# A change to a kernel

A Trainium2 kernel in raw Bass for eight cores. Each change is traced through the code before it is run; then its result is given, and at the end why.

## The inputs

From the reference program:

~~~python
D_MODEL = 2048
BATCH = 16
SEQ = 256
DEPTH = 1
DEC_BATCH = 2
DEC_SEQ = 1024
GRID_W = 64
N_DIR = 2
A_W = D_MODEL // 2
B_W = D_MODEL - A_W
DK_A = 128
DV_A = 128
H_A = A_W // DV_A
DV_B = 256
DK_B = DV_B // 2
H_B = B_W // DV_B
CONV_W = 3
CHUNK = 64
FFN = 4 * D_MODEL
EPS = 1e-6
SPLIT_SIZES = (3 * A_W, A_W, N_DIR * H_A, N_DIR * H_A,
               H_B * DK_B, H_B * DK_B, B_W, B_W, N_DIR * H_B, N_DIR * H_B)
PROJ_W = sum(SPLIT_SIZES)
def setup_inputs(seed: int = 0) -> dict:
    key = jax.random.key(seed)
    ks = jax.random.split(key, 32)
    nrm = jax.random.normal
    d = D_MODEL
    dt = jnp.exp(jax.random.uniform(ks[17], (DEPTH, N_DIR, H_A), minval=np.log(1e-3), maxval=np.log(1e-1)))
    return {
        'x_prompt': nrm(ks[0], (BATCH, SEQ, d), jnp.float32),
        'x_sample': nrm(ks[1], (DEC_BATCH, DEC_SEQ, d), jnp.float32),
        'state_delta': 0.05 * nrm(ks[2], (DEC_BATCH, DEPTH, N_DIR, H_A, DK_A, DV_A), jnp.float32),
        'state_mlstm_C': 0.1 * nrm(ks[3], (DEC_BATCH, DEPTH, N_DIR, H_B, DK_B, DV_B), jnp.float32),
        'state_mlstm_n': 0.1 * nrm(ks[4], (DEC_BATCH, DEPTH, N_DIR, H_B, DK_B), jnp.float32),
        'state_mlstm_m': 0.5 * nrm(ks[5], (DEC_BATCH, DEPTH, N_DIR, H_B), jnp.float32),
        'c': nrm(ks[6], (DEC_BATCH, d), jnp.float32),
        'c_ctx': nrm(ks[7], (d,), jnp.float32),
        'w_ada': 0.5 * d ** -0.5 * nrm(ks[8], (DEPTH, d, 6 * d), jnp.float32),
        'b_ada': 0.01 * nrm(ks[9], (DEPTH, 6 * d), jnp.float32),
        'norm_mix_pre': 1.0 + 0.05 * nrm(ks[10], (DEPTH, d), jnp.float32),
        'norm_mix_post': 1.0 + 0.05 * nrm(ks[11], (DEPTH, d), jnp.float32),
        'norm_ffn_pre': 1.0 + 0.05 * nrm(ks[12], (DEPTH, d), jnp.float32),
        'norm_ffn_post': 1.0 + 0.05 * nrm(ks[13], (DEPTH, d), jnp.float32),
        'w_in': d ** -0.5 * nrm(ks[14], (DEPTH, d, PROJ_W), jnp.float32),
        'conv_w': CONV_W ** -0.5 * nrm(ks[15], (DEPTH, 3 * A_W, CONV_W), jnp.float32),
        'a_log': jnp.log(jax.random.uniform(ks[16], (DEPTH, N_DIR, H_A), minval=1.0, maxval=16.0)),
        'dt_bias': dt + jnp.log(-jnp.expm1(-dt)),
        'norm_a': 1.0 + 0.05 * nrm(ks[18], (DEPTH, DV_A), jnp.float32),
        'mlstm_ibias': -1.0 + 0.1 * nrm(ks[19], (DEPTH, N_DIR, H_B), jnp.float32),
        'mlstm_fbias': jax.random.uniform(ks[20], (DEPTH, N_DIR, H_B), minval=3.0, maxval=6.0),
        'norm_b': 1.0 + 0.05 * nrm(ks[21], (DEPTH, DV_B), jnp.float32),
        'w_out': d ** -0.5 * nrm(ks[22], (DEPTH, d, d), jnp.float32),
        'w_ffn1': d ** -0.5 * nrm(ks[23], (DEPTH, d, FFN), jnp.float32),
        'w_ffn2': FFN ** -0.5 * nrm(ks[24], (DEPTH, FFN, d), jnp.float32),
    }
~~~

## The kernel

This version passes the check below. Parts that the changes do not touch are left out, as marked.

~~~python
import numpy as np
import concourse.bass as bass
import concourse.mybir as mybir
from concourse.bass_utils import run_bass_kernel_spmd
F32 = mybir.dt.float32
BF16 = mybir.dt.bfloat16
F32R = mybir.dt.float32r
AF = mybir.ActivationFunctionType
ALU = mybir.AluOpType
AX = mybir.AxisListType
D = 2048
KC = 16
NT = 1280
NE = 512
NO = NT - NE
NTILE = NT // 128
HOFF, HLEN = [0, 512], [512, 256]
FFN = 8192
EPS = 1e-6
BIG = 30000.0
NCORES = 8
NR = 5
QSC = float(128 ** -0.5)
NA = 64
NU = 96
CNAMES = ['ident', 'trif', 'trib', 'onesl', 'onesr', 'maskf', 'maskb', 'm01f', 'm01b']
P_COND, P_BADA, P_NRM, P_CW, P_NAB, P_FLG, P_GP, P_SM, P_MR, NPRM = 0, 32, 128, 192, 264, 267, 269, 317, 325, 328
LANE = [[0, 1, 2, 3, 4, 5, 6, 7], [8, 9, 7, 6, 5, 4, 9, 8]]
# ... lines 29 to 50 left out
def parts(kind):
    return [(512, 1024), (1024, 1280)] if kind in ('q', 'g', 'bq', 'bo0', 'bo1') else [(0, 512), (512, 1024), (1024, 1280)]
def in_row(kinds, h):
    g, at = [], 0
    for kind in kinds:
        for p, (c0, c1) in enumerate(parts(kind)):
            g.append((at // 8, at % 8, 'f%d' % (len(g) % 2), (kind, h, p)))
            at += (c1 - c0) // 128
    return g
# ... lines 60 to 81 left out
def count_fill():
    n = {'f0': 0, 'f1': 0, 'f2': 0}
    pos, bank = {}, {}
    for it in range(-1, 13):
        for s, u, b, g in fill_of(it):
            pos[g] = n[b]
            bank[g] = b
            n[b] += 1
    return pos, bank
FPOS, FBANK = count_fill()
ADA1 = 32
COL = {'q': (0, 1), 'k': (8, 1), 'v': (16, 1), 'g': (24, 1), 'bq': (32, 1), 'bk': (36, 1),
       'bv0': (40, 2), 'bv1': (41, 2), 'bo0': (48, 2), 'bo1': (49, 2)}
def steps_of(g):
    c0, c1 = parts(g[0])[g[2]]
    return (c1 - c0) // 128
def ends():
    e = {}
    for it in range(-1, 11):
        for s, u, b, g in fill_of(it):
            if g[0] in COL:
                at = 8 * (8 * it + s) + u + steps_of(g)
                e.setdefault((at // 8, at % 8), []).append(g)
    return e
ENDED = ends()
def last_uses():
    w = [('out', c, 0, (0,)) for c in range(16)] + [('out', c, 0, (1,)) for c in range(16)]
    w += [('w1', c, 0, (0,)) for c in range(8)]
    for c in range(8, 32):
        w.append(('w1', c, 0, (0, 1)))
        if c % 3 == 1:
            w.append(('w1', c // 3 - 3, 0, (1,)))
    w += [('w2', c, q, (0, 1)) for c in range(16) for q in (1, 0)]
    w += [('w1', c, 0, (0, 1)) for c in range(32, 64)]
    w += [('w2', c, q, (0, 1)) for c in range(14) for q in (2, 3)]
    return w + [('w2', c, q, (p,)) for p in (0, 1) for c in (14, 15) for q in (2, 3)]
LUSE = last_uses()
# ... lines 119 to 137 left out
WL = weight_order()
WI = {k: i for i, (k, at) in enumerate(WL)}
# ... lines 140 to 157 left out
WDONE = used_up()
def build():
    nc = bass.Bass("TRN2", target_bir_lowering=False)
    cat, offs = make_consts()
    NCF = cat.shape[1]
    def din(name, shape):
        return nc.dram_tensor(name, list(shape), F32, kind="ExternalInput").ap()
    def dout(name, shape):
        return nc.dram_tensor(name, list(shape), F32, kind="ExternalOutput").ap()
# ... lines 167 to 177 left out
    st_m = dout("st_m", [8, 5])
    scr_t = nc.dram_tensor("scr_fm", [32, NT], F32)
    scr = scr_t.ap()
    SEMS = {}
    def sem(name):
        if name not in SEMS:
            SEMS[name] = nc.alloc_semaphore(name=name)
        return SEMS[name]
    def sb(name, shape, dtype):
        return nc.alloc_sbuf_tensor(name, list(shape), dtype)
    scopes = []
    def sbs(name, shape, dtype):
        g = nc.sbuf_tensor(name, list(shape), dtype)
        h = g.__enter__()
        scopes[-1].append(g)
        return h
    def close_scope():
        for g in reversed(scopes.pop()):
            g.__exit__(None, None, None)
    PR = sb("prmt", [128, NPRM], F32)
    ONESB = sb("onesb", [128, 128], BF16)
    IDB = sb("identb", [128, 128], BF16)
    EPSC = sb("epsc", [128, 2], F32)
    WB = [sb("wb%d" % i, [128, 16, 128], BF16) for i in range(NR)]
# ... lines 202 to 209 left out
    CF = sbs("cf", [128, NCF], F32)
    hT = sbs("hT", [128, KC, NT], BF16)
    NFL = sbs("nfl", [128, 1], F32)
    CWF = sbs("cwf", [128, 2, 24], F32)
    EM0 = sbs("em0", [128, 8], F32)
    EMF = sbs("emf", [128, 40], F32)
    negA = sbs("negA", [128, 16], F32)
    EG = sbs("eg", [128, NTILE, 2, 24], F32)
    DS = sbs("ds", [128, NTILE, 104], F32)
    OSS = sbs("oss", [128, 6], F32)
    JNK = sbs("jnk", [128, 2, 256], BF16)
    scopes.append([])
    X = sbs("x", [128, KC, NT], F32)
    SQX = [sbs("sqx%d" % i, [128, NT], BF16) for i in range(2)]
    RVX = sbs("rvx", [128, NT], F32)
    close_scope()
    scopes.append([])
    GR = [sbs("graw%d" % i, [128, NO], BF16) for i in range(3)]
    OO = [sbs("oo%d" % i, [128, 6, 128], F32) for i in range(2)]
    OS = sbs("osum", [128, 6, 128], F32)
    STG = [sbs("stg%d" % i, [128, 2, 128], F32) for i in range(2)]
    CIN = [sbs("cin%d" % i, [128, 2, 257], F32) for i in range(2)]
    scopes.append([])
    RAW = [sbs("raw%d" % i, [128, NT], F32) for i in range(2)]
    Y3 = [sbs("ycv%d" % i, [128, NT], F32) for i in range(3)]
    VSB = sbs("vsb", [128, NT], BF16)
    QN = [sbs("qn0", [128, NO], BF16), None]
    KN = [sbs("kn0", [128, NT], BF16), None]
    scopes.append([])
    TZ = sbs("tz", [128, NTILE, 40], F32)
    TG = sbs("tg", [128, NTILE, 40], F32)
    GL = sbs("gl", [128, NTILE, 24], F32)
    LI = sbs("li", [128, NTILE, 8], F32)
    LBT = sbs("lbt", [128, NTILE, 2, 8], F32)
    CS = sbs("cs", [128, NTILE, 24], F32)
    TOT = sbs("tot", [128, NTILE, 2, 24], F32)
    TRX = sbs("trx", [128, NTILE, 72], F32)
    FM = sbs("fm", [32, NT], F32)
    LFT = sbs("lft", [8, NT], F32)
    LIT = sbs("lit", [8, NT], F32)
    CUM = sbs("cum", [8, NT], F32)
    VMX = sbs("vmx", [8, NT], F32)
    ONE8 = sbs("one8", [8, 256], F32)
    MX4 = sbs("mx4", [8, 5], F32)
    MF = sbs("mf", [8, 5], F32)
    EMS = sbs("ems", [8, 5], F32)
    XD = sbs("xd", [8, 8, 5], F32)
    sbs("behind_x", [128, 1280], F32)
    GW = sbs("gw", [128, KC, 48], BF16)
    close_scope()
    SA = [sbs("sa%d" % d, [128, 128], F32) for d in range(2)]
    SAb = [sbs("sab%d" % d, [128, 128], BF16) for d in range(2)]
    UU = [sbs("uu%d" % i, [128, 2, 128], F32) for i in range(2)]
    WT = [sbs("wt%d" % i, [128, 2, 128], BF16) for i in range(2)]
    ATT = [sbs("att%d" % i, [128, 2, 128], BF16) for i in range(3)]
    QG = [sbs("qg%d" % i, [128, 2, 128], BF16) for i in range(3)]
    KD = [sbs("kd%d" % i, [128, 2, 128], BF16) for i in range(3)]
    VN = [sbs("vn%d" % d, [128, 128], BF16) for d in range(2)]
    BC = [sbs("bc%d" % i, [128, 2, 2, 128], F32) for i in range(2)]
    GE = [sbs("ge%d" % i, [128, 2, 4, 128], F32) for i in range(2)]
    KQ = sbs("kkqk", [128, 2, 2, 128], F32)
    MLR = [sbs("mlr%d" % i, [128, 3, 2, 128], F32) for i in range(2)]
    CQP = [sbs("cqp%d" % i, [128, 2, 2, 128], F32) for i in range(2)]
    CHR = [sbs("chr%d" % i, [128, 2, 128], F32) for i in range(2)]
    TTB = sbs("ttb", [128, 2, 128], BF16)
    KBG = [sbs("kbg%d" % i, [128, 2, 128], BF16) for i in range(2)]
    VB = [sbs("vbt%d" % i, [128, 2, 128], BF16) for i in range(2)]
    SD = [sbs("sd%d" % i, [128, 2, 128], F32) for i in range(2)]
    QN[1] = sbs("qn1", [128, NO], BF16)
    KN[1] = sbs("kn1", [128, NT], BF16)
    KT = [sbs("kt%d" % i, [128, NTILE, 128], BF16) for i in range(2)]
    VT = [sbs("vt%d" % i, [128, NTILE, 128], BF16) for i in range(2)]
    close_scope()
    scopes.append([])
    QB = [None, None]
    KBB = [None, None]
    OG = [None, None]
    KTB = [None, None]
    VE = [None, None]
    KBF = sbs("kbf", [128, NT], F32)
    VBR = sbs("vbr", [128, 2, NT], BF16)
    for i in range(2):
        if i == 1:
            HB = [sbs("hb%d" % j, [128, 6, 256], F32) for j in range(2)]
# ... lines 294 to 298 left out
    HS = sbs("hs", [128, 6, 256], F32)
    DW = [sbs("dw%d" % i, [128, 2, 128], BF16) for i in range(2)]
    KP = [sbs("kp%d" % i, [128, 2, 128], BF16) for i in range(2)]
    TM = [sbs("tm%d" % d, [128, 2], F32) for d in range(2)]
    CN = [sbs("cn%d" % d, [128, 257], F32) for d in range(2)]
    CNb = [sbs("cnb%d" % d, [128, 264], BF16) for d in range(2)]
    STGB = [sbs("stgb%d" % i, [128, 2, 257], F32) for i in range(2)]
# ... lines 306 to 310 left out
    FT = sbs("ft", [128, KC, NO], F32)
    RTB = sbs("rtb", [128, 32, NO], BF16)
    RV = [sbs("rv%d" % p, [128, HLEN[p]], F32) for p in range(2)]
    SQT = [sbs("sqt%d" % i, [128, 512], BF16) for i in range(2)]
    RL = [sbs("rl%d" % i, [128, 512], F32) for i in range(2)]
    RLH = [sbs("rlh%d" % i, [128, 512], F32) for i in range(2)]
    close_scope()
    H2 = yT
    PS = {n: nc.alloc_psum_tensor("ps_" + n, [128, 512], F32)
          for n in ('f0', 'f1', 'f2', 'k', 'i', 'j', 's0', 's1')}
    PSD = [PS['s0'], PS['s1']]
    PDC = [PS['i'], PS['j']]
    def cf(name):
        o, n = offs[name]
        return CF[:, o:o + n]
    def par(c0, n=1):
        return PR[:, c0:c0 + n]
    def wb(i):
        return WB[i % NR]
    def rvt(h):
        return RAW[3 * h % 2]
    def sqb(h):
        return RAW[(3 * h + 1) % 2][:].bitcast(BF16)
    def par2(c0, n):
        return PR[:, c0:c0 + n].unsqueeze(2).to_broadcast([128, n, 2])
    def pcol(c0, c1, k):
        return PR[:, c0:c1].unsqueeze(1).to_broadcast([128, k, c1 - c0])
    def tiles(m):
        return (LANE[0][m % 8], LANE[1][m % 8])
    def dirs(m):
        return (0, 0 if m % 8 < 2 else 1)
    def lanes_out(m):
        return (1,) if m % 8 < 4 else (0, 1)
    def outs(d, c):
        return c if d == 1 else 8 * (c // 16) + max(0, c % 16 - 8)
    def own(t, k=1):
        return slice((t - 4) * 128, (t - 4 + k) * 128)
    def opart(p):
        return slice(HOFF[p], HOFF[p] + HLEN[p])
    def evacuated(e, g):
        e.wait_ge(sem(FBANK[g] + '_fr'), FPOS[g] + 1)
    MO = [offs['maskf'][0], offs['maskb'][0]]
    MASKS = CF[:, MO[0]:MO[0] + 768].rearrange("p (d m n) -> p d m n", d=2, m=3)
    GPS = PS['s0'][:, 0:480].rearrange("p (t n) -> p t n", t=NTILE)
    GTR = ['i', 'j', 'f2']
    ADAB = ['k', 's0', 's1', 'f2']
    def sp_first(e):
        e.dma_start(PR[:], prm).then_inc(sem('prm'), 16)
        for q in range(4):
            e.dma_start(X[:, 4 * q:4 * q + 4, :], xT[512 * q:512 * q + 512, :].rearrange("(k p) n -> p k n", p=128)
                        ).then_inc(sem('x%d' % q), 16)
        e.dma_start(CF[:], cst).then_inc(sem('cst'), 16)
    def pool_first(e):
        e.memset(ONESB[:], 1.0)
        e.memset(EPSC[:, 0:1], EPS)
        e.memset(EPSC[:, 1:2], 1.0).then_inc(sem('cons'), 1)
        for i in range(ADA1 + NR):
            if i >= NR:
                e.wait_ge(sem(WDONE[i - NR][0]), WDONE[i - NR][1])
            (kind, c), at = WL[i]
            e.dma_start(wb(i)[:].rearrange("p k n -> p (k n)"), wsrc[kind][c]).then_inc(sem('w%d' % (i % NR)), 16)
            if i == 24:
                e.dma_start(GW[:].rearrange("p k n -> p (k n)"), w_gate).then_inc(sem('gw'), 16)
# ... lines 374 to 421 left out
    def dve_first(e):
# ... lines 423 to 432 left out
        e.wait_ge(sem('cst'), 16)
        e.tensor_copy(IDB[:], cf('ident')).then_inc(sem('idb'), 1)
        e.wait_ge(sem('nega'), 1)
        e.tensor_scalar(negA[:], negA[:], -1.0, None, ALU.mult).then_inc(sem('nega2'), 1)
# ... lines 437 to 453 left out
    def sp_gates(e):
        e.wait_ge(sem('fm'), 3)
        e.dma_start(scr, FM[:]).then_inc(sem('scr'), 16)
        e.wait_ge(sem('mf'), 1)
        e.dma_start(st_m, MF[:]).then_inc(sem('st_m'), 16)
    def pe_gates(e, n, u):
        if (n, u) == (-8, 5):
# ... lines 461 to 479 left out
    def act_gates(e, n, u):
# ... lines 481 to 484 left out
        if (n, u) == (-7, 2):
            e.wait_ge(sem('g_tr'), 1)
            e.activation(FM[:, 0:512], PS['i'][0:32, :], AF.Copy).then_inc(sem('fm'), 1)
            e.activation(FM[:, 512:1024], PS['j'][0:32, :], AF.Copy).then_inc(sem('fm'), 1)
            e.activation(FM[:, 1024:1280], PS['f2'][0:32, 0:256], AF.Copy).then_inc(sem('fm'), 1)
            e.wait_ge(sem('ds'), 1)
            e.activation(EG[:].rearrange("p t c n -> p (t c n)"), TOT[:].rearrange("p t c n -> p (t c n)"), AF.Exp)
# ... lines 492 to 494 left out
            e.activation(DS[:, :, 64:88], DS[:, :, 64:88], AF.Exp)
            e.activation(DS[:, :, 96:104], DS[:, :, 96:104], AF.Exp).then_inc(sem('dse'), 1)
        if (n, u) == (-6, 2):
            e.wait_ge(sem('mf'), 1)
            e.activation(EMS[:], MF[:], AF.Exp, scale=-1.0).then_inc(sem('ems'), 1)
    def dve_gates(e, n, u):
        if (n, u) == (-8, 0):
# ... lines 502 to 509 left out
            e.scalar_tensor_tensor(TZ[:, :, 32:40], GPS[:, :, 40:48], -1.0, pcol(P_GP + 40, P_GP + 48, NTILE),
                                   ALU.mult, ALU.subtract).then_inc(sem('tz'), 1)
        if (n, u) == (-8, 3):
            e.wait_ge(sem('tg'), 3)
# ... lines 514 to 519 left out
        if (n, u) == (-8, 6):
# ... lines 521 to 541 left out
            e.tensor_tensor(DS[:, :, 16:32], CS[:, :, 0:16], LBT[:].rearrange("p t d n -> p t (d n)"), ALU.add)
            e.tensor_tensor(DS[:, :, 80:88], LI[:], CS[:, :, 16:24], ALU.subtract).then_inc(sem('ds0'), 1)
            e.wait_ge(sem('ds0'), 1)
            e.wait_ge(sem('cs'), 2)
# ... lines 546 to 581 left out
        if (n, u) == (-5, 4):
            e.wait_ge(sem('g_em'), 1)
            e.tensor_copy(EMF[:], PS['k'][:, 0:40]).then_inc(sem('emf'), 1)
    SLOTS = range(-8, 102)
    WAT = {}
    for i in range(ADA1 + NR, len(WL)):
        WAT.setdefault(WL[i - NR][1], []).append(i)
    SILU = {(3, 4): ('k', 0), (3, 5): ('q', 0), (3, 6): ('g', 0), (3, 7): ('v', 0), (4, 0): ('g', 1)}
    CWI = [1, 0, 2]
    CONV = {(1, 3): (0, 0), (1, 4): (0, 1), (1, 5): (0, 2), (2, 1): (1, 0), (2, 2): (1, 1), (2, 3): (1, 2),
            (3, 3): (2, 0), (3, 4): (2, 1), (3, 5): (2, 2)}
    FILL = {}
# ... lines 594 to 596 left out
    def sp_mix(e):
        sp_gates(e)
        e.wait_ge(sem('scr'), 16)
        e.wait_ge(sem('dse'), 1)
        for n in SLOTS:
            m = n + 1
            if 0 <= m < NA:
                h = m // 8
                if m >= 2:
                    e.wait_ge(sem('ga'), m - 1)
                    e.wait_ge(sem('geb'), m - 1)
                for d in range(2):
                    src = bass.AP(scr_t, (16 * dirs(m)[d] + 8 + h) * NT + tiles(m)[d] * 128, [[0, 128], [-8 * NT, 2], [1, 128]])
                    e.dma_start(BC[m % 2][:, d], src).then_inc(sem('bc%d' % (m % 2)), 16)
            if -4 <= n < 60 and n % 8 == 4:
                h = n // 8 + 1
                if h >= 2:
                    for d in range(2):
                        e.wait_ge(sem('sd%d' % d), 16 * (h - 2) + 2 + 4 * d)
                e.dma_start(SD[h % 2][:], sdelta[:, h].rearrange("d p n -> p d n")).then_inc(sem('sdl%d' % (h % 2)), 16)
            if 60 <= n < 92 and n % 8 == 4:
                b = n // 8 - 7
                if b >= 2:
# ... lines 620 to 635 left out
    def pool_mix(e):
        for n in SLOTS:
            it, s = n // 8, n % 8
            h = it + 1
            for u in range(8):
# ... lines 641 to 647 left out
                    e.wait_ge(sem('slu'), 3 * h + 2)
                    e.tensor_tensor(sqb(h)[:, 0:NO], Y3[1][:, NE:NT], Y3[1][:, NE:NT], ALU.mult).then_inc(sem('sq'), 1)
                if 0 <= n < NA and u == 3:
                    p = n % 2
                    if n >= 2:
                        e.wait_ge(sem('j_ev'), 6 * (n - 2) + 1)
                    e.wait_ge(sem('kq_sb'), n + 1)
                    e.wait_ge(sem('gea'), n + 1)
                    e.tensor_tensor(MLR[p][:, 0].bitcast(F32R), KQ[:, 0], GE[p][:, :, 0, :], ALU.mult).then_inc(sem('m'), 1)
                    e.tensor_tensor(MLR[p][:, 1].bitcast(F32R), KQ[:, 0], GE[p][:, :, 1, :], ALU.mult)
                    idb = cf('ident').unsqueeze(1).to_broadcast([128, 2, 128])
                    e.tensor_tensor(MLR[p][:, 2].bitcast(F32R), idb, MLR[p][:, 0], ALU.subtract
                                    )._wait_ge(sem('m'), n + 1).then_inc(sem('mlr'), 1)
                if 0 <= n < NA and u == 5:
                    hh, ts = n // 8, tiles(n)
                    if n >= 3:
                        e.wait_ge(sem('kv0'), 2 * (n - 2))
                        e.wait_ge(sem('kv1'), 2 * (n - 2))
                    e.wait_ge(sem('geb'), n + 1)
                    e.wait_ge(sem('qn'), hh + 1)
                    for d in lanes_out(n):
                        ins = e.tensor_tensor(QG[n % 3][:, d, :], QN[hh % 2][:, own(ts[d])], GE[n % 2][:, d, 3, :], ALU.mult)
                    ins.then_inc(sem('qg'), 1)
                for i in WAT.get((n, u), []):
# ... lines 672 to 763 left out
    def pe_mix(e):
        e.wait_ge(sem('idb'), 1)
        e.wait_ge(sem('mod1'), 4)
        for n in SLOTS:
            if n == -2:
                e.wait_ge(sem('emf'), 1)
                e.wait_ge(sem('dse'), 1)
                e.wait_ge(sem('scr'), 16)
                e.wait_ge(sem('st_m'), 16)
            for u in range(8):
                pe_gates(e, n, u)
                m, ci = n - 2, u // 4
                if 0 <= m < NA and u % 4 == 0:
                    c = 2 * m + ci
                    if ci == 0:
                        e.wait_ge(sem('j_ev'), 6 * m + 6)
                    for d in range(2):
                        e.wait_ge(sem('sd%d' % d), c + 1)
                        e.matmul(PSD[d][:, 0:128], WT[m % 2][:, d, :], SAb[d][:], start=True, stop=True
                                 ).then_inc(sem('ws%d' % d), 1)
                if 0 <= m < NA and u % 4 == 2:
                    c = 2 * m + ci
                    if ci == 0:
                        e.wait_ge(sem('qg'), m + 1)
                        e.wait_ge(sem('ak'), m + 1)
                    for d in range(2):
                        ch = ci if dirs(m)[d] == 0 else 1 - ci
# ... lines 791 to 816 left out
                                 ).then_inc(sem('dc%d' % d), 1)
                m, k = n - 1, u + 1
                if 0 <= m < NA and k <= 6:
                    p = m % 2
                    if k == 1:
                        e.wait_ge(sem('mlr'), m + 1)
                        if m >= 1:
                            e.wait_ge(sem('i_ev'), 6 * m)
                        P, Q = MLR[p][:, 0], MLR[p][:, 1]
                    else:
                        e.wait_ge(sem('i_ev'), 6 * m + k - 1)
                        P, Q = CQP[(k - 1) % 2][:, 1], CQP[(k - 1) % 2][:, 0]
                    R = MLR[p][:, 2] if k == 2 else CHR[(k - 1) % 2][:]
# ... lines 830 to 839 left out
                    if k >= 2:
                        if k > 2 or m >= 1:
                            e.wait_ge(sem('j_ev'), 6 * m + k - 2)
                        for d in range(2):
                            ins = e.matmul(PS['j'][:, d * 128:d * 128 + 128], Q[:, d, :].bitcast(F32R), R[:, d, :].bitcast(F32R),
                                           start=True, stop=True)
                        ins.then_inc(sem('j_mm'), 1)
                if 0 <= m < NA and k == 7:
                    p = m % 2
                    e.wait_ge(sem('kbv'), m + 1)
                    e.wait_ge(sem('i_ev'), 6 * m + 5)
                    e.wait_ge(sem('j_ev'), 6 * m + 5)
                    for d in range(2):
                        ins = e.matmul(PS['i'][:, d * 128:d * 128 + 128], TTB[:, d, :], VB[p][:, d, :], start=True, stop=True)
                    ins.then_inc(sem('i_mm'), 1)
                    for d in range(2):
                        ins = e.matmul(PS['j'][:, d * 128:d * 128 + 128], KBG[p][:, d, :], TTB[:, d, :], start=True, stop=True)
                    ins.then_inc(sem('j_mm'), 1)
                if 0 <= n < NA and u == 1:
                    h, ts = n // 8, tiles(n)
                    if n >= 1:
                        e.wait_ge(sem('kq_sb'), n)
                    e.wait_ge(sem('kn'), h + 1)
                    e.wait_ge(sem('qn'), h + 1)
                    for d in range(2):
                        tk = slice(ts[d] * 128, ts[d] * 128 + 128)
                        ins = e.matmul(PS['k'][:, d * 128:d * 128 + 128], KN[h % 2][:, tk], KN[h % 2][:, tk], start=True, stop=True)
                    for d in lanes_out(n):
                        tk = slice(ts[d] * 128, ts[d] * 128 + 128)
                        ins = e.matmul(PS['k'][:, 256 + d * 128:384 + d * 128], KN[h % 2][:, tk], QN[h % 2][:, own(ts[d])],
                                       start=True, stop=True)
                    ins.then_inc(sem('kq_ps'), 1)
                m = n - 1
                if NA <= m < NU and u == 1:
                    b, ts = m // 8 - 8, tiles(m)
                    if m == NA:
                        e.wait_ge(sem('kq_sb'), NA)
                    else:
                        e.wait_ge(sem('dw'), m - NA)
                    e.wait_ge(sem('kbb'), b + 1)
                    evacuated(e, ('bq', b, 0))
                    evacuated(e, ('bq', b, 1))
                    for d in lanes_out(m):
                        tk = slice(ts[d] * 128, ts[d] * 128 + 128)
                        ins = e.matmul(PS['k'][:, d * 128:d * 128 + 128], KBB[b % 2][:, tk], QB[b % 2][:, own(ts[d])], start=True, stop=True)
                    ins.then_inc(sem('kq_ps'), 1)
                pe_fill(e, n, u)
    def act_mix(e):
        def evac_wait(g):
            e.wait_ge(sem(FBANK[g] + '_ps'), FPOS[g] + 1)
        for n in SLOTS:
# ... lines 891 to 893 left out
            for u in range(8):
# ... lines 895 to 900 left out
                if 0 <= m < NA and k == 7:
                    if m >= 2:
                        for d in range(2):
                            e.wait_ge(sem('vn%d' % d), 2 * (m - 2) + 2)
                    e.activation(UU[m % 2][:], PS['i'][:, 0:256].rearrange("p (d n) -> p d n", d=2), AF.Copy
                                 )._wait_ge(sem('i_mm'), 6 * m + 6).then_inc(sem('i_ev'), 1)
                if 0 <= n < NA:
                    p, hh, ts = n % 2, n // 8, tiles(n)
                    if u == 1:
                        e.wait_ge(sem('ga'), n + 1)
                        for d in range(2):
                            cl = dirs(n)[d] * 8 + hh
                            e.activation(GE[p][:, d, 0, :], GE[p][:, d, 0, :], AF.Exp, bias=DS[:, ts[d], cl:cl + 1])
                            ins = e.activation(GE[p][:, d, 1, :], GE[p][:, d, 1, :], AF.Exp, bias=DS[:, ts[d], 16 + cl:17 + cl], scale=-1.0)
                        ins.then_inc(sem('gea'), 1)
                    if u == 2:
                        if n >= 1:
                            e.wait_ge(sem('mlr'), n)
                            e.wait_ge(sem('ak'), n)
                        if len(lanes_out(n)) == 2:
                            e.activation(KQ[:].rearrange("p a d n -> p (a d n)"), PS['k'][:], AF.Copy
                                         )._wait_ge(sem('kq_ps'), n + 1).then_inc(sem('kq_sb'), 1)
                        else:
                            e.wait_ge(sem('kq_ps'), n + 1)
                            e.activation(KQ[:, 0].rearrange("p d n -> p (d n)"), PS['k'][:, 0:256], AF.Copy)
                            e.activation(KQ[:, 1, 1, :], PS['k'][:, 384:512], AF.Copy).then_inc(sem('kq_sb'), 1)
                    if u == 3:
                        if n >= 2:
                            e.wait_ge(sem('qg'), n - 1)
                        d0 = lanes_out(n)[0]
                        e.activation(GE[p][:, d0:2, 3, :], BC[p][:, d0:2, 1, :], AF.Exp)
                        for d in lanes_out(n):
                            cl = dirs(n)[d] * 8 + hh
                            ins = e.activation(GE[p][:, d, 2, :], GE[p][:, d, 2, :], AF.Exp, bias=DS[:, ts[d], cl:cl + 1])
                        ins.then_inc(sem('geb'), 1)
                    if u == 4:
# ... lines 937 to 970 left out
                for g in ENDED.get((n, u), []):
# ... lines 972 to 974 left out
                    if kind in ('k', 'q', 'v'):
# ... lines 976 to 982 left out
                        evac_wait(g)
                        e.activation(RAW[j % 2][:, c0:c1], ps[:, 0:c1 - c0], AF.Copy).then_inc(sem(FBANK[g] + '_fr'), 1)
                if h <= 7 and (s, u) in ((1, 2), (2, 0), (3, 2)):
                    i = s - 1
# ... lines 987 to 995 left out
                    cw = P_CW + 24 + CWI[i] * 8 + h
                    e.activation(Y3[i][:, c0:NT], RAW[(3 * h + i) % 2][:, c0:NT], AF.Copy, scale=PR[:, cw:cw + 1]).then_inc(sem('ctr'), 1)
                if h <= 7 and (s, u) in SILU:
                    kind, p = SILU[(s, u)]
# ... lines 1000 to 1029 left out
                if h <= 7 and (s, u) in ((6, 2), (6, 3)):
# ... lines 1031 to 1034 left out
                    e.activation(VT[h % 2][:, 5 * (u - 2):5 * (u - 2) + 5, :].rearrange("p t n -> p (t n)"),
                                 PS[FBANK[g]][:].bitcast(BF16)[:, 0:640], AF.Copy).then_inc(sem(FBANK[g] + '_fr'), 1)
                if 1 <= it <= 8 and s == 2 and u in (1, 3):
                    if u == 1:
# ... lines 1039 to 1047 left out
                for g in ENDED.get((n, u), []):
# ... lines 1049 to 1052 left out
                    if kind in ('bv0', 'bv1'):
                        evac_wait(g)
                        if gb >= 1 and kind == 'bv0' and p == 0:
                            for i in range(4):
                                e.wait_ge(sem(FBANK[('btv', gb - 1, i)] + '_ps'), FPOS[('btv', gb - 1, i)] + 1)
                        e.activation(VBR[:, int(kind[2]), c0:c1], ps, AF.Copy).then_inc(fr, 1)
                    elif kind == 'bq':
                        evac_wait(g)
                        if gb >= 2:
                            e.wait_ge(sem('nd0'), 8 * (gb - 1))
                            e.wait_ge(sem('nd1'), 16 * (gb - 1))
                        e.activation(QB[gb % 2][:, opart(p)], ps, AF.Copy, scale=QSC).then_inc(fr, 1)
                    elif kind in ('bo0', 'bo1'):
                        evac_wait(g)
# ... lines 1067 to 1069 left out
                if 0 <= b <= 3:
                    if s == 1 and u == 4:
                        if b >= 2:
                            e.wait_ge(sem('kq_ps'), NA + 8 * (b - 1))
                        for p in range(3):
                            evacuated(e, ('bk', b, p))
                        if b == 1:
                            e.wait_ge(sem('qg'), NA)
                        e.activation(KBB[b % 2][:], KBF[:], AF.Copy).then_inc(sem('kbb'), 1)
                    if s == 6 and u == 1:
                        og = OG[b % 2][:].rearrange("p j n -> p (j n)")
# ... lines 1081 to 1106 left out
    def dve_mix(e):
        def evac_wait(g):
            e.wait_ge(sem(FBANK[g] + '_ps'), FPOS[g] + 1)
        for n in SLOTS:
            it, s = n // 8, n % 8
            h, b = it + 1, it - 7
            for u in range(8):
                dve_gates(e, n, u)
                if (n, u) == (0, 0):
                    e.wait_ge(sem('sdl0'), 16)
                    e.tensor_copy(SAb[0][:], SD[0][:, 0, :]).then_inc(sem('sd0'), 1)
# ... lines 1118 to 1218 left out
                if 0 <= m < NA and k <= 6:
                    if k >= 2:
                        e.wait_ge(sem('j_mm'), 6 * m + k - 1)
                        ps = PS['j'][:, 0:256].rearrange("p (d n) -> p d n", d=2)
                        R = MLR[m % 2][:, 2] if k == 2 else CHR[(k - 1) % 2][:]
                        dst = CHR[k % 2][:].bitcast(F32R) if k <= 5 else TTB[:]
                        e.tensor_tensor(dst, R, ps, ALU.add).then_inc(sem('j_ev'), 1)
                if 0 <= m < NA and k == 7:
                    if m >= 2:
                        e.wait_ge(sem('ws0'), 2 * (m - 2) + 2)
                        e.wait_ge(sem('ws1'), 2 * (m - 2) + 2)
                    e.tensor_copy(WT[m % 2][:], PS['j'][:, 0:256].rearrange("p (d n) -> p d n", d=2)
                                  )._wait_ge(sem('j_mm'), 6 * m + 6).then_inc(sem('j_ev'), 1)
                if 0 <= n < NA:
                    p, hh, ts = n % 2, n // 8, tiles(n)
                    if u == 0:
                        if n >= 2:
                            e.wait_ge(sem('mlr'), n - 1)
                            e.wait_ge(sem('ak'), n - 1)
                        e.wait_ge(sem('bc%d' % p), 32 * (n // 2 + 1))
                        mk = MASKS if n % 8 >= 2 else MASKS[:, 0].unsqueeze(1).to_broadcast([128, 2, 3, 128])
                        e.tensor_tensor(GE[p][:, :, 0, :], BC[p][:, :, 0, :], mk[:, :, 0, :], ALU.add)
                        e.tensor_tensor(GE[p][:, :, 1:3, :], BC[p][:, :, 1, :].unsqueeze(2).to_broadcast([128, 2, 2, 128]),
                                        mk[:, :, 1:3, :], ALU.add).then_inc(sem('ga'), 1)
                    if u == 4:
                        for i in range(2):
                            evacuated(e, ('tk', hh, i))
                        if n >= 3:
                            e.wait_ge(sem('kv0'), 2 * (n - 2))
                            e.wait_ge(sem('kv1'), 2 * (n - 2))
                        for d in range(2):
                            cl = 64 + dirs(n)[d] * 8 + hh
                            e.tensor_scalar(KD[n % 3][:, d, :], KT[hh % 2][:, ts[d], :], DS[:, ts[d], cl:cl + 1], None, ALU.mult)
                        e.wait_ge(sem('kq_sb'), n + 1)
                        d0 = lanes_out(n)[0]
                        e.tensor_tensor(ATT[n % 3][:, d0:2, :], KQ[:, 1, d0:2, :], GE[p][:, d0:2, 2, :], ALU.mult
                                        )._wait_ge(sem('geb'), n + 1).then_inc(sem('ak'), 1)
                m = n - 1
                if NA <= m < NU and u == 2:
                    bb, ts = m // 8 - 8, tiles(m)
                    if m >= NA + 2:
                        if outs(0, 2 * (m - NA - 2) + 2) >= 1:
                            e.wait_ge(sem('nd0'), outs(0, 2 * (m - NA - 2) + 2))
                        e.wait_ge(sem('nd1'), 2 * (m - NA - 2) + 2)
                    e.wait_ge(sem('kq_ps'), m + 1)
                    for d in lanes_out(m):
                        cl = 80 + dirs(m)[d] * 4 + bb
                        ins = e.scalar_tensor_tensor(DW[m % 2][:, d, :], PS['k'][:, d * 128:d * 128 + 128], DS[:, ts[d], cl:cl + 1],
# ... lines 1267 to 1293 left out
                if h <= 7 and s == 5 and u == 4:
                    if h >= 2:
                        e.wait_ge(sem('kq_ps'), 8 * (h - 1))
                    e.tensor_tensor(KN[h % 2][:], Y3[0][:], rvt(h)[:], ALU.mult)._wait_ge(sem('rv'), 2 * h + 1).then_inc(sem('kn'), 1)
                if h <= 7 and (s, u) in ((6, 5), (6, 6)):
# ... lines 1299 to 1377 left out
    BK = ['f0', 'f1', 'f2', 's0', 's1']
    GRP = {}
    LASTN = {}
# ... lines 1381 to 1391 left out
    RTN = {x: i + 1 for i, x in enumerate(W1SEQ)}
    def need_rt(c0, p):
        return max(RTN[(c, p)] for c in range(c0, c0 + 16))
    def sp_ffn(e):
# ... lines 1396 to 1405 left out
        e.wait_ge(sem('ys'), 512)
        e.wait_ge(sem('st_m'), 16)
        e.wait_ge(sem('std0'), 512)
        e.wait_ge(sem('std1'), 512)
        e.wait_ge(sem('stc0'), 256)
        e.wait_ge(sem('stc1'), 256)
    def pool_ffn(e):
        for i in WAT[(10 ** 6, 0)]:
            e.wait_ge(sem(WDONE[i - NR][0]), WDONE[i - NR][1])
            key = WL[i][0]
            e.dma_start(wb(i)[:].rearrange("p k n -> p (k n)"), wsrc[key[0]][key[1]]).then_inc(sem('w%d' % (i % NR)), 16)
    def pe_ffn(e):
        sq = [0]
        def norm_part(bank, c, p):
            e.wait_ge(sem('sqf'), sq[0] + 1)
            e.matmul(PS[bank][:, 0:HLEN[p]], ONESB[:], SQT[sq[0] % 2][:, 0:HLEN[p]], start=c == 0, stop=c == 15).then_inc(sem('pn'), 1)
            sq[0] += 1
# ... lines 1423 to 1476 left out
    FNORM = {}
# ... lines 1478 to 1482 left out
        def square(src, p, s1, v1):
            if sq[0] >= 2:
                e.wait_ge(sem('pn'), sq[0] - 1)
            e.activation(SQT[sq[0] % 2][:, 0:HLEN[p]], src, AF.Square)._wait_ge(s1, v1).then_inc(sem('sqf'), 1)
            sq[0] += 1
        rms_n = [0]
        def rms(bank, p):
            rms_n[0] += 1
            e.wait_ge(sem('pn'), sq[0])
            e.activation(RV[p][:], PS[bank][:, 0:HLEN[p]], AF.Ln, scale=1.0 / D, bias=EPSC[:, 0:1]).then_inc(sem('rvd'), 1)
            e.activation(RV[p][:], RV[p][:], AF.Exp, scale=-0.5)._wait_ge(sem('rvd'), rms_n[0]).then_inc(sem('rvf'), 1)
        def h2(c, p):
            e.activation(H2[:, c, opart(p)], RLH[c % 2][:, 0:HLEN[p]], AF.Identity, scale=a2[:, c, p:p + 1], bias=modT[:, 48 + c, p:p + 1]
                         )._wait_ge(sem('rlx'), 16 * p + c + 1).then_inc(sem('h2'), 1)
        def out_square(c, p):
            j, before = GRP[('out', c, 0, p)]
            square(FT[:, c, opart(p)], p, sem('e%d' % j), before + 1)
# ... lines 1500 to 1535 left out
        def bank(g):
            return PS[BK[GRP[g][0]]][:, 0:HLEN[g[3]]]
        def evac(c, p):
            g = ('out', c, 0, p)
            e.tensor_copy(FT[:, c, opart(p)], bank(g))._wait_ge(sem('w_done'), LASTN[g]).then_inc(sem('e%d' % GRP[g][0]), 1)
        def x1_part(c, p):
            e.tensor_tensor(FT[:, c, opart(p)], FT[:, c, opart(p)], RV[p][:], ALU.mult).then_inc(sem('mixn'), 1)
            e.scalar_tensor_tensor(X1[:, c, opart(p)], FT[:, c, opart(p)], g1p[:, c, p:p + 1], X1[:, c, opart(p)], ALU.mult, ALU.add
                                   )._wait_ge(sem('mixn'), 16 * p + c + 1).then_inc(sem('x1d'), 1)
        def h2_part(c, p):
            if p + c >= 2:
                e.wait_ge(sem('h2'), 16 * p + c - 1)
            e.tensor_tensor(RLH[c % 2][:, 0:HLEN[p]], X1[:, c, opart(p)], RV[p][:], ALU.mult).then_inc(sem('rlx'), 1)
        def squares(n1):
            c, p = W1SEQ[n1]
            j, before = GRP[('w1', c, 0, p)]
            e.wait_ge(sem('e%d' % j), before + 1)
            r = RL[n1 % 2][:, 0:HLEN[p]]
            e.tensor_tensor(RTB[:, c % 32, opart(p)], r, r, ALU.mult).then_inc(sem('rt'), 1)
        def w2_evac(c, hs, p):
            g = ('w2', c, hs, p)
            dst = FT[:, c, opart(p)]
            e.wait_ge(sem('w_done'), LASTN[g])
            if hs == 0:
                e.tensor_copy(dst, bank(g)).then_inc(sem('e%d' % GRP[g][0]), 1)
            else:
                e.tensor_tensor(dst, dst, bank(g), ALU.add).then_inc(sem('e%d' % GRP[g][0]), 1)
        def last_part(c, p):
            e.tensor_tensor(FT[:, c, opart(p)], FT[:, c, opart(p)], RV[p][:], ALU.mult).then_inc(sem('ftn'), 1)
            e.scalar_tensor_tensor(FT[:, c, opart(p)], FT[:, c, opart(p)], g2p[:, c, p:p + 1], X1[:, c, opart(p)], ALU.mult, ALU.add
                                   )._wait_ge(sem('ftn'), 16 * p + c + 1).then_inc(sem('ft'), 1)
# ... lines 1567 to 1612 left out
        def _(e):
            sp_first(e)
            sp_mix(e)
            sp_ffn(e)
        @block.scalar
        def _(e):
            act_first(e)
            act_mix(e)
            act_ffn(e)
        @block.vector
        def _(e):
            dve_first(e)
            dve_mix(e)
            dve_ffn(e)
        @block.gpsimd
        def _(e):
            pool_first(e)
            pool_mix(e)
            pool_ffn(e)
        @block.tensor
        def _(e):
            pe_first(e)
            pe_mix(e)
            pe_ffn(e)
    return nc
PROMPT_SEQS = [[0], [1], [2], [3], [4, 5, 6], [7, 8, 9], [10, 11, 12], [13, 14, 15]]
def backwards(core):
    return core in (0, 2)
def turn(v, n):
    return np.concatenate([v[..., n:2 * n], v[..., 0:n]], axis=-1)
def pack(w):
    n = w.shape[1] // 128
    return np.ascontiguousarray(w.reshape(KC, 128, n, 128).transpose(2, 1, 0, 3)).reshape(n, 128, 2048)
def cols(v):
    return v.reshape(-1, 128).T
# ... lines 1648 to 1680 left out
    for core in range(NCORES):
        m = dict(shared)
        back = 1 if backwards(core) else 0
        order = slice(None, None, -1 if back else 1)
# ... lines 1685 to 1708 left out
_CACHE = {}
# ... lines 1710 to 1725 left out
    for core in range(NCORES):
        o = r[core]
        back = backwards(core)
        order = slice(None, None, -1 if back else 1)
# ... lines 1730 to 1744 left out
~~~

## The check

Each version is built for the chip and then run in the instruction-level simulator with its race detector on. The run must end, and the outputs must be finite and agree with the reference within bounds. A version can fail by a data race, a semaphore race, a deadlock, NaN or inf, wrong values, a read of memory that it has not written, or a refusal by the build. The simulator fills memory that was never written with NaN and refuses most reads of bytes that still belong to an earlier tile.

## Change 1, to the kernel above

~~~diff
--- before.py
+++ after.py
@@ -267,7 +267,6 @@
     VN = [sbs("vn%d" % d, [128, 128], BF16) for d in range(2)]
     BC = [sbs("bc%d" % i, [128, 2, 2, 128], F32) for i in range(2)]
     GE = [sbs("ge%d" % i, [128, 2, 4, 128], F32) for i in range(2)]
-    KQ = sbs("kkqk", [128, 2, 2, 128], F32)
     MLR = [sbs("mlr%d" % i, [128, 3, 2, 128], F32) for i in range(2)]
     CQP = [sbs("cqp%d" % i, [128, 2, 2, 128], F32) for i in range(2)]
     CHR = [sbs("chr%d" % i, [128, 2, 128], F32) for i in range(2)]
@@ -351,6 +350,7 @@
         e.wait_ge(sem(FBANK[g] + '_fr'), FPOS[g] + 1)
     MO = [offs['maskf'][0], offs['maskb'][0]]
     MASKS = CF[:, MO[0]:MO[0] + 768].rearrange("p (d m n) -> p d m n", d=2, m=3)
+    PKQ = PS['k'][:].rearrange("p (a d n) -> p a d n", a=2, d=2)
     GPS = PS['s0'][:, 0:480].rearrange("p (t n) -> p t n", t=NTILE)
     GTR = ['i', 'j', 'f2']
     ADAB = ['k', 's0', 's1', 'f2']
@@ -651,13 +651,9 @@
                     p = n % 2
                     if n >= 2:
                         e.wait_ge(sem('j_ev'), 6 * (n - 2) + 1)
-                    e.wait_ge(sem('kq_sb'), n + 1)
-                    e.wait_ge(sem('gea'), n + 1)
-                    e.tensor_tensor(MLR[p][:, 0].bitcast(F32R), KQ[:, 0], GE[p][:, :, 0, :], ALU.mult).then_inc(sem('m'), 1)
-                    e.tensor_tensor(MLR[p][:, 1].bitcast(F32R), KQ[:, 0], GE[p][:, :, 1, :], ALU.mult)
+                    e.wait_ge(sem('m'), n + 1)
                     idb = cf('ident').unsqueeze(1).to_broadcast([128, 2, 128])
-                    e.tensor_tensor(MLR[p][:, 2].bitcast(F32R), idb, MLR[p][:, 0], ALU.subtract
-                                    )._wait_ge(sem('m'), n + 1).then_inc(sem('mlr'), 1)
+                    e.tensor_tensor(MLR[p][:, 2].bitcast(F32R), idb, MLR[p][:, 0], ALU.subtract).then_inc(sem('mlr'), 1)
                 if 0 <= n < NA and u == 5:
                     hh, ts = n // 8, tiles(n)
                     if n >= 3:
@@ -820,6 +816,7 @@
                     p = m % 2
                     if k == 1:
                         e.wait_ge(sem('mlr'), m + 1)
+                        e.wait_ge(sem('lm'), m + 1)
                         if m >= 1:
                             e.wait_ge(sem('i_ev'), 6 * m)
                         P, Q = MLR[p][:, 0], MLR[p][:, 1]
@@ -858,7 +855,8 @@
                 if 0 <= n < NA and u == 1:
                     h, ts = n // 8, tiles(n)
                     if n >= 1:
-                        e.wait_ge(sem('kq_sb'), n)
+                        e.wait_ge(sem('ak'), n)
+                        e.wait_ge(sem('lm'), n)
                     e.wait_ge(sem('kn'), h + 1)
                     e.wait_ge(sem('qn'), h + 1)
                     for d in range(2):
@@ -873,7 +871,7 @@
                 if NA <= m < NU and u == 1:
                     b, ts = m // 8 - 8, tiles(m)
                     if m == NA:
-                        e.wait_ge(sem('kq_sb'), NA)
+                        e.wait_ge(sem('ak'), NA)
                     else:
                         e.wait_ge(sem('dw'), m - NA)
                     e.wait_ge(sem('kbb'), b + 1)
@@ -913,17 +911,6 @@
                             e.activation(GE[p][:, d, 0, :], GE[p][:, d, 0, :], AF.Exp, bias=DS[:, ts[d], cl:cl + 1])
                             ins = e.activation(GE[p][:, d, 1, :], GE[p][:, d, 1, :], AF.Exp, bias=DS[:, ts[d], 16 + cl:17 + cl], scale=-1.0)
                         ins.then_inc(sem('gea'), 1)
-                    if u == 2:
-                        if n >= 1:
-                            e.wait_ge(sem('mlr'), n)
-                            e.wait_ge(sem('ak'), n)
-                        if len(lanes_out(n)) == 2:
-                            e.activation(KQ[:].rearrange("p a d n -> p (a d n)"), PS['k'][:], AF.Copy
-                                         )._wait_ge(sem('kq_ps'), n + 1).then_inc(sem('kq_sb'), 1)
-                        else:
-                            e.wait_ge(sem('kq_ps'), n + 1)
-                            e.activation(KQ[:, 0].rearrange("p d n -> p (d n)"), PS['k'][:, 0:256], AF.Copy)
-                            e.activation(KQ[:, 1, 1, :], PS['k'][:, 384:512], AF.Copy).then_inc(sem('kq_sb'), 1)
                     if u == 3:
                         if n >= 2:
                             e.wait_ge(sem('qg'), n - 1)
@@ -1240,6 +1227,14 @@
                         e.tensor_tensor(GE[p][:, :, 0, :], BC[p][:, :, 0, :], mk[:, :, 0, :], ALU.add)
                         e.tensor_tensor(GE[p][:, :, 1:3, :], BC[p][:, :, 1, :].unsqueeze(2).to_broadcast([128, 2, 2, 128]),
                                         mk[:, :, 1:3, :], ALU.add).then_inc(sem('ga'), 1)
+                    if u == 2:
+                        if n >= 2:
+                            e.wait_ge(sem('j_ev'), 6 * (n - 2) + 1)
+                            e.wait_ge(sem('mlr'), n - 1)
+                        e.wait_ge(sem('gea'), n + 1)
+                        e.wait_ge(sem('kq_ps'), n + 1)
+                        e.tensor_tensor(MLR[p][:, 0].bitcast(F32R), PKQ[:, 0], GE[p][:, :, 0, :], ALU.mult).then_inc(sem('m'), 1)
+                        e.tensor_tensor(MLR[p][:, 1].bitcast(F32R), PKQ[:, 0], GE[p][:, :, 1, :], ALU.mult).then_inc(sem('lm'), 1)
                     if u == 4:
                         for i in range(2):
                             evacuated(e, ('tk', hh, i))
@@ -1249,9 +1244,8 @@
                         for d in range(2):
                             cl = 64 + dirs(n)[d] * 8 + hh
                             e.tensor_scalar(KD[n % 3][:, d, :], KT[hh % 2][:, ts[d], :], DS[:, ts[d], cl:cl + 1], None, ALU.mult)
-                        e.wait_ge(sem('kq_sb'), n + 1)
                         d0 = lanes_out(n)[0]
-                        e.tensor_tensor(ATT[n % 3][:, d0:2, :], KQ[:, 1, d0:2, :], GE[p][:, d0:2, 2, :], ALU.mult
+                        e.tensor_tensor(ATT[n % 3][:, d0:2, :], PKQ[:, 1, d0:2, :], GE[p][:, d0:2, 2, :], ALU.mult
                                         )._wait_ge(sem('geb'), n + 1).then_inc(sem('ak'), 1)
                 m = n - 1
                 if NA <= m < NU and u == 2:
~~~

### Trace

1. The diff in order.
   - The 2048-byte SBUF tensor `KQ` is removed from between `GE` and `MLR`.
   - `PKQ`, a view of PSUM bank 'k', is added.
   - Pool at u == 3 keeps only the `MLR[p][:, 2]` subtract, behind 'm'.
   - PE at k == 1 also waits on 'lm'.
   - The PE write of bank 'k' waits on 'ak' and 'lm' instead of 'kq_sb', and at m == NA on 'ak'.
   - The ACT copy at u == 2 goes, with its waits on 'mlr', 'ak' and 'kq_ps'.
   - DVE at u == 2 now writes `MLR[p][:, 0]` and `MLR[p][:, 1]` from PSUM.
   - The `ATT` product reads `PKQ`.

2. Does PE overwrite bank 'k' before DVE has read it? For n = 0, PE has passed 'emf' at n == -2, which covers the earlier `PS['k'][:, 0:40]` read. For n = 1 it waits 'ak' >= 1 and 'lm' >= 1, which are tile 0's ATT and second product. For n = 63 it waits for 63 of each. At m = 64 it waits 'ak' >= 64; ATT of tile 63 comes after both products on DVE, whose queue the Trainium skill's PSUM page calls strict FIFO. The bank has one writing and one reading engine in this phase, so this closes.

3. Are the new DVE operands legal? Each product has one PSUM input and one SBUF input, and an SBUF output. The VectorE row of the same PSUM page permits reads, and the limit of one PSUM tensor input is kept. On direction-0 tiles with one output lane, `d0:2` takes only lane 1, which PE wrote at columns 384:512. The first half is written for both lanes. No unwritten column is read.

4. Is MLR reused too early? For n = 2 DVE waits 'j_ev' >= 1 and 'mlr' >= 1. The first implies tile 0's k = 2 matmul, after its k = 1 matmul on PE, so both MLR reads are done; the second covers Pool's read of slot 0. For n = 63 the values are 367 and 62, the same relation. Pool reads slot 0 after 'm' >= n + 1, and PE reads slot 1 after 'lm' >= m + 1. Closed.

5. Is there a cycle? DVE slot n, u = 2 needs 'kq_ps' n + 1 from PE u = 1 and 'gea' n + 1 from ACT u = 1. PE u = 1 needs 'ak' n, from DVE slot n - 1, u = 4. The printed edges of the changed waits point backwards in the slot order. The left-out lines cannot be checked for further uses of 'kq_sb'. No cycle is visible.

6. Removing `KQ` also moves every later tensor of that scope 2048 bytes down. That scope is reopened over the closed gates scope, so overlaps must be recomputed. Offsets from the end of `KN[0]`, gates scope: TZ 0, TG 1600, GL 3200, LI 4160, LBT 4480, CS 5120, TOT 6080, TRX 8000, FM 10880, LFT 16000, LIT 21120, CUM 26240, VMX 31360, ONE8 36480 to 37504. Then come MX4, MF and EMS (20 bytes each, 32 if padded), and XD (160 bytes), ending near 37760. `behind_x` runs to about 42880 and GW to about 44416.

7. The later scope: SA and SAb end at 1536, UU 3584, WT 4608, ATT 6144, QG 7680, KD 9216, VN 9728, BC 13824, GE 22016. Before the change: KQ 24064, MLR 30208, CQP 34304, CHR 36352, TTB 36864, KBG 37888, VB 38912, then `SD[0]` 38912 to 39936, wholly inside the unused `behind_x`. After it: MLR 28160, CQP 32256, CHR 34304, TTB 34816, KBG 35840, VB 36864, and `SD[0]` 36864 to 37888. It now lies over the tail of ONE8 and over all of MX4, MF, EMS and XD, with or without the padding.

8. When is `SD[0]` written? In `sp_mix`, `if -4 <= n < 60 and n % 8 == 4` holds at n = -4, and h = -1 + 1 = 0, so no 'sd' wait runs. Before it SP has waited 'fm' >= 3, 'mf' >= 1, 'scr' >= 16 and 'dse' >= 1. Nothing paces SP's slots -8 to -4, so the DMA goes out as soon as those hold.

9. Do those waits cover the readers of the overlaid bytes? `e.dma_start(st_m, MF[:]).then_inc(sem('st_m'), 16)` was issued just before, and SP does not wait for 'st_m' there; the printed waits on it are PE's at n == -2 and SP's at the end. The Trainium skill's DMA page states that DMAs on one queue are not ordered without the completion semaphore. So the state DMA's read of MF and the SD load's write are unordered.

10. The ACT line at (-6, 2), `e.activation(EMS[:], MF[:], AF.Exp, scale=-1.0)`, needs only 'mf' >= 1. SP's 'dse' comes from ACT's earlier (-7, 2) block, so it does not cover this read of MF and write of EMS. 'ems' is not waited on by SP in printed lines. These accesses also race with the load into `SD[0]`. The uses of XD are in left-out lines and are not needed for the finding.

11. Do other shifted tensors matter? `KT[0]` moves to 43008 to 45568 and now meets GW. GW is a gate weight, whose use lies in left-out lines, presumably before the DVE gate reads of GPS at slot -8; `KT[0]` follows a later transpose. That point is left open and is not needed.

12. The bank 'k' handover, the apparent risk, closes by 'ak' and 'lm'. The fault is the shifted `SD[0]`: its load writes MF's bytes with no wait against the st_m DMA or ACT's EMS read. This is unordered on every schedule, with wrong `st_m` or EMS values as only a later consequence. The forecast is a data race.

Verdict before the run: it fails with a data race (chance of passing: 5 in 100).

### Result

The version failed with a data race.

~~~text
RaceCondition: Single-core race (core 0)
WRITE(sd0) without proper synchronization with prior op READ(mf) that updates st_m to 16, but this WRITE only waited on st_m >= 0. Both are SDMA packets (numbered per (queue, engine) ring, over the whole run, in the order their producers registered them): prior is packets on HWDGE queue of SP (qSPDynamicHW) engines 0,1,2,3,4,5,6,7 (#7 on engine 0); current is packets on HWDGE queue of SP (qSPDynamicHW) engines 0,1,2,3,4,5,6,7,8,9,10,11,12,13,14,15 (#8 on engine 0): the two DMAs spray these bytes over their engines differently (or the simulator does not know which engine moves which byte of one [cut]
Prior Instruction I-55 :  SP DMACopy out=[dt.float32@st_m_set:[[5, 8], [1, 5]]] in=[dt.float32@mf_set:[[5, 8], [1, 5]]] queue=qSPDynamicHW mode=Copy oob_is_err=True cce_op=AluOpType.bypass single_packet=False ant_dge_precooked=True  update:S[st_m]+=16
Current Instruction I-58 :  SP DMACopy out=[dt.float32@sd0_set:[[256, 128], [128, 2], [1, 128]]] in=[dt.float32@sdelta_set:[[128, 128], [131072, 2], [1, 128]]] queue=qSPDynamicHW mode=Copy oob_is_err=True cce_op=AluOpType.bypass single_packet=False ant_dge_precooked=True  update:S[sdl0]+=16
~~~

## Trying a fix

Step 9, on the layout of steps 6 and 7: prior I-55 reads `mf` and raises 'st_m' to 16; current I-58 writes `sd0`, having waited for 0. The message is cut. Replacing the 2048 bytes cures MF, EMS, XD and `KT[0]` together; extra waits would cover each separately.

~~~diff
--- before.py
+++ after.py
@@ -268,4 +268,5 @@
     BC = [sbs("bc%d" % i, [128, 2, 2, 128], F32) for i in range(2)]
     GE = [sbs("ge%d" % i, [128, 2, 4, 128], F32) for i in range(2)]
+    sbs("behind_ge", [128, 2, 2, 128], F32)
     MLR = [sbs("mlr%d" % i, [128, 3, 2, 128], F32) for i in range(2)]
     CQP = [sbs("cqp%d" % i, [128, 2, 2, 128], F32) for i in range(2)]
~~~

The unused 2048 bytes put `SD[0]` back at 38912, inside `behind_x`, and `KT[0]` at 45056, past GW's end near 44416. The space total returns to that of the passing kernel. The direct PSUM reads and their 'm', 'lm' and 'ak' waits stay. The remaining risk is a second fault: the removed ACT copy also waited on 'mlr' and 'ak', and a left-out ACT write may have relied on those waits. Chance of passing: 88 in 100.

The patched version passed the check.

The run confirms that `SD[0]` is safe at its old offset, in the simulator and not on a chip. The patch cures the fault, since the bytes no longer meet, and gives up the 2048 bytes that the change freed. That it cures `KT[0]` is not shown: step 11 left that conflict open. `KN[1]` still lies over `GW` at 42880 to 44416, as in the passing kernel, so `GW`'s last reader there rests on left-out lines.

## Why change 1 failed

The rule is that when two DMAs touch the same bytes and one of them writes, the second must be ordered after the completion of the first, as a rule by a wait on its semaphore; it rests on the Trainium skill's DMA page. Only a write after an earlier read is ordered without that, and only where both packets are in the same ring, that is one queue of one engine. Here the message puts the read on engines 0 to 7 and the write on engines 0 to 15, spread differently, so the shared queue does not order them. Before the change the placement alone protected these lines: `SD[0]` lay inside the unused `behind_x`. A chip could be harmed too, for that page says that nothing orders DMAs across engines. Not run on a chip.

The trace in hindsight. The forecast was right. Steps 6 to 9 decided it, and the recount gives the same offsets; step 4's 367 and 62 also hold. Step 9's conclusion holds, but its reason is too broad: within one ring a later write does come after an earlier read, and the pair is unordered because the two DMAs are spread differently over the engines.

Step 10's second conflict, ACT's read of `MF` and write of `EMS` at (-6, 2), stands in the printed lines but was not the reported pair. The patched version removes it by placement. It also takes `KT[0]` off `GW`. The same pass settles, for the simulator, the 'kq_sb' doubt of step 5 and the bank 'k' handover.

To carry over. When a change deletes a tensor from a scope that reuses memory freed by an earlier one, recompute the offsets of everything after it and check each early load, DMAs above all, against every unfinished reader and writer of the old bytes. A wait that the data was produced is no wait that an outgoing DMA has read it.
